# A change to a kernel

A Trainium2 kernel in raw Bass. Each change is traced through the code before it is run; then its result is given, and at the end why.

## The inputs

From the reference program:

~~~python
D_MODEL = 1024
BATCH = 1
SEQ = 256
DEPTH = 2
CONF_WIDTH = 512
CONF_KERNEL = 31
SSM_D_INNER = 1024
SSM_HEADDIM = 64
SSM_HEADS = SSM_D_INNER // SSM_HEADDIM
SSM_GROUPS = 2
SSM_STATE = 128
SSM_CONV = 4
SSM_CHUNK = 128
SSM_XBC = SSM_D_INNER + 2 * SSM_GROUPS * SSM_STATE
ATTN_HEADS = 8
ATTN_HEAD_DIM = 64
ATTN_WIDTH = ATTN_HEADS * ATTN_HEAD_DIM
MOBA_BLOCK = 256
MOBA_TOPK = 3
MOBA_Q_CHUNK = 64
FFN_DENSE = 2816
N_EXPERTS = 8
MOE_TOPK = 2
FFN_EXPERT = 3584
N_BRANCHES = 3
EPS = 1e-6
IN_SPLITS = (2 * CONF_WIDTH, SSM_D_INNER, SSM_XBC, SSM_HEADS, 3 * ATTN_WIDTH, N_BRANCHES * D_MODEL)
IN_WIDTH = 2 * CONF_WIDTH + SSM_D_INNER + SSM_XBC + SSM_HEADS + 3 * ATTN_WIDTH + N_BRANCHES * D_MODEL
kernel_name = 'hybrid_conformer_ssd_moba_moe_block'
~~~

The reference program's inputs, by name, type and shape:

~~~text
x: float32 [1, 256, 1024]
c: float32 [1, 1024]
norm1_w: float32 [2, 1024]
norm2_w: float32 [2, 1024]
ada_w: float32 [2, 1024, 6144]
ada_b: float32 [2, 6144]
w_in: float32 [2, 1024, 8208]
conf_conv_w: float32 [2, 31, 512]
conf_conv_b: float32 [2, 512]
conf_ln_w: float32 [2, 512]
conf_ln_b: float32 [2, 512]
conf_out: float32 [2, 512, 1024]
ssm_conv_w: float32 [2, 4, 1536]
ssm_conv_b: float32 [2, 1536]
ssm_dt_bias: float32 [2, 16]
ssm_A_log: float32 [2, 16]
ssm_D: float32 [2, 16]
ssm_norm_w: float32 [2, 1024]
ssm_out: float32 [2, 1024, 1024]
attn_out: float32 [2, 512, 1024]
mix_out: float32 [2, 1024, 1024]
ffn_w_gate: float32 [1, 1024, 2816]
ffn_w_up: float32 [1, 1024, 2816]
ffn_w_down: float32 [1, 2816, 1024]
moe_router_w: float32 [1, 1024, 8]
moe_router_b: float32 [1, 8]
moe_w_gate: float32 [1, 8, 1024, 3584]
moe_w_up: float32 [1, 8, 1024, 3584]
moe_w_down: float32 [1, 8, 3584, 1024]
final_norm_w: float32 [1024]
~~~

## The kernel

This version passes the check below. Parts that the changes do not touch are left out, as marked.

~~~python
import concourse.bass as bass
from concourse import mybir
from contextlib import ExitStack
P = 128
D_MODEL, SEQ, DEPTH = 1024, 256, 2
KT = D_MODEL // P
TT = SEQ // P
CONF_WIDTH, CONF_TAPS = 512, 31
CT = CONF_WIDTH // P
HEADS_S, GROUPS = 16, 2
DI = 1024
XT = 12
SSM_TAPS = 4
HEADS_A, DH = 8, 64
IN_WIDTH = 8208
DT_COL = 3584
# ... lines 17 to 19 left out
PADC = CONF_TAPS - 1
VAL, GLU, Z, XBC, Q, K, V, GATE = 0, 4, 8, 16, 28, 32, 36, 40
W_CHUNKS = 32
LOOPED = 12
ADA_CHUNKS = 24
ADA_FIRST = 8
SLOTS = 6
ADA_SLOTS = 2
# ... lines 28 to 35 stand in the diff
        order += [("w", l, n) for n in range(W_CHUNKS)]
        order += [("conf", l, a) for a in range(2)] + [("attn", l, a) for a in range(2)]
        order += [("ssm", l, a) for a in range(4)] + [("mix", l, a) for a in range(4)]
        if l == 0:
            for g in range(GD):
                order += [("g", 0, g), ("u", 0, g)] + ([("d", 0, g - 1)] if g else [])
            order += [("d", 0, GD - 1)]
    plan, last, fills, nxt = {}, {}, [0] * SLOTS, 0
    for key in order:
        if key[0] in "gud":
            slot = {"g": 0, "u": 2, "d": 4}[key[0]] + key[2] % 2
        else:
            slot, nxt = nxt % SLOTS, nxt + 1
        fills[slot] += 1
        plan[key] = (slot, fills[slot], last.get(slot))
        last[slot] = key
    return order, plan, last, fills
def trunk(nc, x, c, norm1_w, norm2_w, ada_w, ada_b, w_in, conf_conv_w, conf_conv_b, conf_ln_w, conf_ln_b, conf_out,
          ssm_conv_w, ssm_conv_b, ssm_dt_bias, ssm_A_log, ssm_D, ssm_norm_w, ssm_out, attn_out, mix_out,
          ffn_w_gate, ffn_w_up, ffn_w_down, moe_router_w, moe_router_b, moe_w_gate, moe_w_up, moe_w_down,
          final_norm_w, out):
# ... lines 57 to 62 left out
    with ctx:
        def sb(name, shape, dt=fp32):
            return ctx.enter_context(nc.sbuf_tensor(name, shape, dt))
        def sem(name):
            return ctx.enter_context(nc.semaphore(name))
        ring = sb("ring", [P, SLOTS, 2048])
        proj = sb("proj", [P, 64, SEQ])
        aring = sb("aring", [P, ADA_SLOTS, 2048])
        xT = sb("xT", [P, KT, SEQ])
        hT = sb("hT", [P, KT, SEQ])
        sq = sb("sq", [P, KT, SEQ])
        xc = sb("xc", [P, XT, SEQ])
# ... lines 75 to 77 left out
        b_tm = sb("b_tm", [P, GROUPS, P])
        heads = sb("heads", [P, 1536])
        cbm = sb("cbm", [P, GROUPS, TT, P])
        ident = sb("ident", [P, P])
# ... lines 82 to 86 left out
        pcol = sb("pcol", [P, DEPTH, ROWS])
        cwcol = sb("cwcol", [P, DEPTH, CONF_TAPS * CT])
        swcol = sb("swcol", [P, DEPTH, SSM_TAPS * XT])
        ccol = sb("ccol", [P, KT])
        dcol = sb("dcol", [P, DEPTH, KT])
# ... lines 92 to 99 left out
        dts = sb("dts", [P, 5, TT, HEADS_S])
        acum = sb("acum", [P, TT, HEADS_S])
        dec = sb("dec", [P, 2, HEADS_S])
# ... lines 103 to 107 left out
        ps = ctx.enter_context(nc.psum_tensor("ps", [P, 8, 512], fp32))
        x_in = proj[:, 0:8, :].rearrange("p (t a) n -> p t (a n)", t=TT)
        xs_tm = proj[:, XBC:XBC + 8, :].rearrange("p (t a) n -> p t (a n)", t=TT)
        prev = proj[:, XBC + 8:XBC + 12, :].rearrange("p (g a) n -> p g (a n)", g=GROUPS)
        xdt = proj[:, 0:8, :].rearrange("p (t a) n -> p t (a n)", t=TT)
        xdtd = sq[:, 0:4, :].rearrange("p a n -> p (a n)")
        ao = proj[:, V:V + 4, :]
        ysq = proj[:, Q:Q + 8, :]
        merged = hT
        xg_next = hT
        hm = proj[:, 0:4, :].rearrange("p (b j) n -> p b j n", b=2)
        sil = proj[:, 4:6, :]
        hsm = proj[:, 44:46, 0:P]
        pg_m = proj[:, 6:8, :]
        ysb = proj[:, 8:16, :].rearrange("p (t a) n -> p t (a n)", t=TT)
        xg = proj[:, 16:24, :]
        h_tm = proj[:, 24:32, :].rearrange("p (t a) n -> p t (a n)", t=TT)
        p_m = proj[:, 40:42, :]
# ... lines 126 to 131 stand in the diff
        pT = heads[:, 768:1536].rearrange("p (b n) -> p b n", b=2)
        aacc = proj[:, GATE:GATE + ADA_CHUNKS, :]
        slot_i = sc[:, 0, 0:SEQ].bitcast(i32)
        prow, cwrow, swrow = (v_tm[:, 0:2, 128 * i:128 * i + 128] for i in range(3))
        dall = v_tm[:, 0:2, 384:384 + HEADS_S]
        rt = cdec[:, :, :].rearrange("p a b -> p (a b)")[:, 0:20 * TT * EXPERTS].rearrange(
            "p (i t e) -> p i t e", t=TT, e=EXPERTS)
        gr = xc[:, 0:6, :].rearrange("p (a b) n -> p a b n", a=3)
        full = [sem(f"ring_full{s}") for s in range(SLOTS)]
        x_in_s = sem("x_loaded")
        par_s = [sem(f"params_loaded{l}") for l in range(DEPTH)]
        cst_s = sem("consts_made")
        pcst = sem("pool_step")
        prow_s = sem("param_rows_transposed")
        pcol_s = sem("param_cols_ready")
        ccol_s = sem("c_act_ready")
        xtr_s = sem("x_transposed")
        x_s = sem("x_ready")
        sq_s = sem("norm_squares")
        st_s = sem("norm_sums")
        var_s = sem("norm_var")
# ... lines 153 to 160 stand in the diff
        dtmm_s = sem("dt_mm")
        dtin_s = sem("dt_biased")
        dtexp_s = sem("dt_exp")
        dt_s = sem("dt_ready")
        dtln_s = sem("dt_ln")
        proj_s = sem("proj_mm")
# ... lines 167 to 215 left out
        mg_s = sem("merge_step")
# ... lines 217 to 239 left out
        vst = sem("vector_step")
# ... lines 241 to 270 left out
        def by_size(eng, count, body):
# ... lines 272 to 274 left out
                    return
                with eng.If(count <= SIZES[i]):
                    body(SIZES[i])
                with eng.Else():
                    at(i + 1)
                    eng.nop()
# ... lines 281 to 290 stand in the diff
                if before is not None:
                    sp.wait_ge(*released(before))
                if kind == "w":
                    src, dst = columns(w_in[l], 256 * a + (HEADS_S if 256 * a >= DT_COL else 0), 256), wide(s)
                elif kind == "conf":
                    src, dst = columns(conf_out[l], 512 * a, 512), half(s)
                elif kind == "attn":
                    src, dst = columns(attn_out[l], 512 * a, 512), half(s)
                elif kind == "ssm":
                    src, dst = columns(ssm_out[l], 256 * a, 256), wide(s)
                elif kind == "mix":
                    src, dst = columns(mix_out[l], 256 * a, 256), wide(s)
                elif kind == "g":
                    src, dst = columns(ffn_w_gate[0], 256 * a, 256), wide(s)
                elif kind == "u":
                    src, dst = columns(ffn_w_up[0], 256 * a, 256), wide(s)
                else:
                    src, dst = ffn_w_down[0][256 * a:256 * a + 256, :].rearrange("(j p) n -> p j n", p=P), rows2(s)
                sp.dma_start(dst, src).then_inc(full[s], 16)
            for s in range(6):
                sp.wait_ge(*released(LAST[s]))
            def expert_loads(e, g, b):
                sp.wait_ge(gu_s, e * (2 * GE) + g * 2 + 2 * GD - 2)
                col = g * 256
                sp.dma_start(wide(b), moe_w_gate[ds(e, 1)].rearrange("e (k p) n -> p (e k) n", p=P)[:, :, ds(col, 256)]
                             ).then_inc(full[b], 16)
                sp.dma_start(wide(2 + b), moe_w_up[ds(e, 1)].rearrange("e (k p) n -> p (e k) n", p=P)[:, :, ds(col, 256)]
                             ).then_inc(full[2 + b], 16)
            def expert_down(e, g, b):
                sp.wait_ge(dn_s, e * GE + g + DN0 + GD - 1)
                q = e * GE + g
                sp.dma_start(rows2(4 + b), moe_w_down.rearrange("e r n -> (e r) n")[ds(q * 256, 256), :]
                             .rearrange("(j p) n -> p j n", p=P)).then_inc(full[4 + b], 16)
            with sp.Fori(0, EXPERTS) as e:
# ... lines 325 to 327 left out
                with sp.Fori(1, GE // 2) as i:
# ... lines 329 to 332 left out
            for t in range(TT):
                sp.wait_ge(o_s, 2 * t + 2)
                sp.dma_start(out[0, t * P:(t + 1) * P, :], o_tm[:, t, :]).then_inc(od_s, 16)
            sp.wait_ge(od_s, 16 * TT)
        @block.gpsimd
        def _(pool):
            g = nc.gpsimd
            g.memset(ones[:, :], 1.0).then_inc(pcst, 1)
            g.memset(ident[:, :], 0.0).then_inc(pcst, 1)
# ... lines 342 to 344 left out
            g.affine_select(out=ident[:, :], in_=ident[:, :], compare_op=ALU.not_equal, fill=1.0, base=0,
                            pattern=[[-1, P]], channel_multiplier=1).then_inc(cst_s, 1)
            g.affine_select(out=triu[:, :], in_=ones[:, :], compare_op=ALU.is_ge, fill=0.0, base=0,
                            pattern=[[1, P]], channel_multiplier=-1).then_inc(cst_s, 1)
            g.affine_select(out=striu[:, :], in_=ones[:, :], compare_op=ALU.is_gt, fill=0.0, base=0,
                            pattern=[[1, P]], channel_multiplier=-1).then_inc(cst_s, 1)
            for c0 in (0, 256):
                g.affine_select(out=amask[:, c0:c0 + P], in_=amask[:, c0:c0 + P], compare_op=ALU.is_ge, fill=NEG,
# ... lines 353 to 365 stand in the diff
                return v.rearrange("(m p) -> m p", p=P)
# ... lines 367 to 373 stand in the diff
                yield swrow[0:SSM_TAPS * XT, l, :], ssm_conv_w[l].rearrange("k (m p) -> (k m) p", p=P)
            for l in (layer,):
                yield wdt[:, l, :, :], w_in[l][:, DT_COL:DT_COL + HEADS_S].rearrange("(k p) n -> p k n", p=P)
                yield dtb[:, l, :], ssm_dt_bias[l:l + 1, :].broadcast_to([P, HEADS_S])
                yield alog[:, l, :], ssm_A_log[l:l + 1, :].broadcast_to([P, HEADS_S])
                yield dall[:, l, :], ssm_D[l:l + 1, :].broadcast_to([P, HEADS_S])
            if layer == 0:
# ... lines 381 to 391 stand in the diff
                    last = nc.tensor.transpose(ps[:, m // 2, (m % 2) * SEQ + t * P:(m % 2) * SEQ + (t + 1) * P],
                                               x_in[:, t, m * P:(m + 1) * P], ident[:, :])
# ... lines 394 to 403 stand in the diff
                for k in range(KT):
                    last = mm(ps[:, 2, 0:SEQ], ones[:, :], sq[:, k, :], start=(k == 0), stop=(k == KT - 1))
# ... lines 406 to 412 stand in the diff
                    last = nc.tensor.transpose(ps[:, 3 + q % 2, j * P:(j + 1) * P],
                                               aacc[:, 2 * q + j // 2, (j % 2) * P:(j % 2 + 1) * P], ident[:, :])
                last.then_inc(atr_s, 1)
            def w_chunk(l, n, s, fill):
                pe.wait_ge(full[s], fill)
                for j in range(2):
# ... lines 419 to 422 left out
            def scores(l, h):
                if h >= 2:
                    pe.wait_ge(msk_s, HEADS_A * l + h - 1)
                p0 = DH * (h % 2)
                q, k = proj[p0:p0 + DH, Q + h // 2, :], proj[p0:p0 + DH, K + h // 2, :]
                mm(ps[:, 3 + h % 2, 0:P], q[:, 0:P], k[:, 0:P], start=True, stop=True)
                mm(ps[:, 3 + h % 2, P:P + SEQ], q[:, P:SEQ], k[:, :], start=True, stop=True).then_inc(sc_s, 1)
            def probs_transpose(l, h):
                pe.wait_ge(pr_s, HEADS_A * l + h + 1)
                for i in range(3):
                    last = nc.tensor.transpose(ps[:, 5 + h % 2, i * P:(i + 1) * P], sc[:, h % 2, (0, 1, 2)[i] * P:
                                               ((0, 1, 2)[i] + 1) * P], ident[:, :])
                last.then_inc(ptr_s, 1)
            def pv(l, h):
# ... lines 437 to 439 left out
                c0, p0 = (h // 2) % 2 * SEQ, DH * (h % 2)
                mm(ps[p0:p0 + DH, 7, c0:c0 + SEQ], v_tm[:, 0, h * DH:(h + 1) * DH], pT[:, h % 2, 0:SEQ],
                   start=True, stop=False)
                mm(ps[p0:p0 + DH, 7, c0 + P:c0 + SEQ], v_tm[:, 1, h * DH:(h + 1) * DH], pT[:, h % 2, SEQ:384],
# ... lines 444 to 453 left out
            def y_batch(l, k):
# ... lines 455 to 458 left out
                for r in range(4):
                    h = 4 * hb + r
                    p0, c0 = DH * (h % 2), (r // 2) * SEQ + cc * P
                    dst = ps[p0:p0 + DH, 5 + hb % 2, c0:c0 + P]
                    last = mm(dst, xdt[:, cc, h * DH:(h + 1) * DH], seg[:, k % 2, r, :], start=True, stop=(cc == 0))
                    if cc == 1:
                        last = mm(dst, prev[:, hb // 2, (h % 8) * DH:(h % 8 + 1) * DH], cdec[:, r, :],
                                  start=False, stop=True)
                last.then_inc(y_s, 1)
            def out_pair(l, idx, s, view, kk, cols, rhs):
                pair = 16 * l + idx
                if pair >= 2:
                    pe.wait_ge(mg_s, pair - 1)
# ... lines 472 to 484 left out
            def down(slot, b, n, first, stop):
                for j in range(2):
                    for t in range((n + P - 1) // P):
                        rows = min(P, n - t * P)
                        for hf in range(2):
                            dst = ps[0:rows, 2 + 2 * t + hf, :] if rows > HALF else ps[HALF * hf:HALF * hf + rows, 4, :]
                            last = mm(dst, hm[:, b, j, t * P:t * P + rows],
                                      rows2(slot)[:, j, hf * 512:(hf + 1) * 512],
                                      start=(first and j == 0), stop=(stop and j == 1))
                last.then_inc(dn_s, 1)
            for l in range(DEPTH):
                if l == 0:
                    for q in range(ADA_FIRST // 2):
                        ada_transpose(0, q)
                norm_sums(2 * l)
                for t in range(TT):
                    for k in range(KT):
                        if t == 0:
                            pe.wait_ge(h_s, 2 * KT * l + k + 1)
                        last = mm(ps[:, 2, 256 + t * HEADS_S:256 + (t + 1) * HEADS_S], hT[:, k, t * P:(t + 1) * P],
                                  wdt[:, l, k, :], start=(k == 0), stop=(k == KT - 1))
# ... lines 506 to 516 left out
                pe.wait_ge(cv_s, CV0 + (l + 1) * CT * CONF_TAPS)
                for k in range(CT):
                    last = mm(ps[:, 2, 0:SEQ], ones[:, :], cacc[:, k, :], start=(k == 0), stop=(k == CT - 1))
# ... lines 520 to 523 left out
                if l == 0:
                    for q in range(ADA_FIRST // 2, ADA_CHUNKS // 2):
                        ada_transpose(0, q)
                    pe.wait_ge(ared_s, ADA_CHUNKS // 2)
# ... lines 528 to 610 left out
                pe.wait_ge(mg_s, 16 * l + 12)
# ... lines 612 to 616 left out
                if l == 0:
# ... lines 618 to 632 left out
                    pe.wait_ge(hm_s, HM0 + 2 * GD)
# ... lines 634 to 674 left out
            with pe.Fori(0, EXPERTS) as e:
# ... lines 676 to 678 left out
                def small_expert():
# ... lines 680 to 689 left out
                    def group_down(gi, b, tiles, groups, first, stop):
                        pe.wait_ge(hm_s, tiles + HM0)
                        nc.tensor.transpose(ps[:, 4 + b, 0:P], hsm[:, b, :], ident[:, :]).then_inc(ht_s, 1)
# ... lines 693 to 747 left out
                def prepare(n):
# ... lines 749 to 751 left out
                    for st in range(slot_tiles):
                        for t in range(TT):
                            last = nc.tensor.transpose(ps[:, 6, st * SEQ + t * P:st * SEQ + (t + 1) * P],
                                                       pg_m[:, t, st * P:(st + 1) * P], ident[:, :])
# ... lines 756 to 769 left out
            norm_sums(2 * DEPTH)
            pe.wait_ge(h_s, (2 * DEPTH + 1) * KT)
            for t in range(TT):
                for m in range(KT):
                    last = nc.tensor.transpose(ps[:, 4 + 2 * t + m // 4, (m % 4) * P:(m % 4 + 1) * P],
                                               hT[:, m, t * P:(t + 1) * P], ident[:, :])
# ... lines 776 to 778 left out
        def _(act):
            a_ = nc.scalar.activation
            steps = [0]
            def then_wait(ins):
                steps[0] += 1
                ins.then_inc(ast, 1)
                act.wait_ge(ast, steps[0])
# ... lines 786 to 793 stand in the diff
                act.wait_ge(var_s, ni + 1)
                a_(rs[:, 1, :], rs[:, 0, :], ACT.Sqrt).then_inc(sd_s, 1)
            def shift(ni, factor, shift_cols):
                for m in range(KT):
                    act.wait_ge(nx_s, KT * ni + m + 1)
                    a_(hT[:, m, :], sq[:, m, :], ACT.Identity, bias=shift_cols[:, m:m + 1],
                       scale=factor[:, m:m + 1]).then_inc(h_s, 1)
            def evac(l, n):
                act.wait_ge(proj_s, W_CHUNKS * l + n + 1)
                a_(proj[:, 2 * n:2 * n + 2, :], ps[:, n % 2, :].rearrange("p (a b) -> p a b", a=2),
                   ACT.Copy).then_inc(ev_s, 1)
            def evac_y(n):
                if n == HALF:
                    for hf in range(2):
                        last = a_(ysb[0:HALF, 0, hf * 512:(hf + 1) * 512], ps[HALF * hf:HALF * (hf + 1), 2, :], ACT.Copy)
                    last.then_inc(ye_s, 1)
                    return
                for t in range((n + P - 1) // P):
                    rows = min(P, n - t * P)
                    for hf in range(2):
                        src = ps[0:rows, 2 + 2 * t + hf, :] if rows > HALF else ps[HALF * hf:HALF * hf + rows, 4, :]
                        last = a_(ysb[0:rows, t, hf * 512:(hf + 1) * 512], src, ACT.Copy)
                last.then_inc(ye_s, 1)
            for l in range(DEPTH):
# ... lines 818 to 820 left out
                a_(dts[:, 1, :, :], dts[:, 1, :, :], ACT.Exp, scale=-1.0).then_inc(dtexp_s, 1)
                a_(alog[:, l, :], alog[:, l, :], ACT.Exp).then_inc(dtexp_s, 1)
                act.wait_ge(dtexp_s, 2 * l + 2)
                a_(dts[:, 2, :, :], dts[:, 1, :, :], ACT.Ln, bias=1.0).then_inc(dtln_s, 1)
# ... lines 825 to 827 left out
                a_(proj[:, GLU:GLU + CT, :], proj[:, GLU:GLU + CT, :], ACT.Sigmoid).then_inc(sig_s, 1)
                for n in range(4, 17):
                    evac(l, n)
                for q in range(3):
                    act.wait_ge(xv_s, 3 * l + q + 1)
                    a_(xc[:, 4 * q:4 * q + 4, :], xc[:, 4 * q:4 * q + 4, :], ACT.Silu).then_inc(xsil_s, 1)
                evac(l, 17)
                a_(proj[:, Z:Z + 8, :], proj[:, Z:Z + 8, :], ACT.Silu).then_inc(zs_s, 1)
                act.wait_ge(cx_s, l + 1)
                a_(csq[:, :, :], cacc[:, :, :], ACT.Square).then_inc(csq_s, 1)
# ... lines 838 to 843 left out
                a_(b_tm[:, :, :], ps[:, 7, 0:SEQ].rearrange("p (a b) -> p a b", a=2), ACT.Copy).then_inc(xse_s, 1)
                act.wait_ge(acs_s, l + 1)
                a_(dec[:, 1, :], dec[:, 0, :], ACT.Exp).then_inc(dcy_s, 1)
                evac(l, 19)
                act.wait_ge(cvr_s, l + 1)
                a_(rs[:, 1, :], rs[:, 0, :], ACT.Sqrt).then_inc(csd_s, 1)
# ... lines 850 to 854 left out
                def lmat_exp(k):
# ... lines 856 to 858 left out
                    a_(seg[:, k % 2, :, :], seg[:, k % 2, :, :], ACT.Exp).then_inc(ls_s, 1)
                for i in range(12):
# ... lines 861 to 870 left out
                    if i == 0:
                        for t in range(TT):
                            act.wait_ge(vt_s, 2 * l + t + 1)
                            a_(v_tm[:, t, :], ps[:, 5 + t, :], ACT.Copy).then_inc(vtm_s, 1)
                    if 1 <= i <= 4:
                        for h in (2 * i - 2, 2 * i - 1):
                            act.wait_ge(ptr_s, HEADS_A * l + h + 1)
                            a_(pT[:, h % 2, :], ps[:, 5 + h % 2, 0:384], ACT.Copy).then_inc(pte_s, 1)
                    if i == 4:
                        for g in range(GROUPS):
                            act.wait_ge(stt_s, 2 * l + g + 1)
                            a_(prev[:, g, :], ps[:, 5 + g, :], ACT.Copy).then_inc(prev_s, 1)
# ... lines 883 to 887 left out
                for g in range(GROUPS):
                    act.wait_ge(yz_s, 4 * l + 2 * g + 2)
                    a_(ysq[:, 4 * g:4 * g + 4, :], proj[:, Z + 4 * g:Z + 4 * g + 4, :], ACT.Square).then_inc(gsq_s, 1)
                act.wait_ge(gv_s, l + 1)
                a_(gr[:, 1, :, :], gr[:, 0, :, :], ACT.Sqrt).then_inc(gsd_s, 1)
                norm(2 * l + 1)
                shift(2 * l + 1, acolw[:, 1, :], modc[:, 24:32])
                if l == 0:
                    for T in range(2 * GD):
                        act.wait_ge(gu_s, T + 1)
                        a_(sil[:, T % 2, :], ps[:, T % 2, 0:SEQ], ACT.Silu).then_inc(sil_s, 1)
                    act.wait_ge(dn_s, DN0 + GD)
# ... lines 900 to 906 left out
            a_(rt[:, 8, :, 1:2], rt[:, 8, :, 0:1], ACT.Exp).then_inc(rx_s, 1)
            act.wait_ge(rk_s, 2)
            with act.Fori(0, EXPERTS) as e:
                count = act.value_load(cnt[0:1, ds(e, 1)], min_val=0, max_val=SEQ)
                def expert(n):
                    if n == HALF:
                        with act.Fori(0, GE // 2) as i:
                            for b in range(2):
                                act.wait_ge(gu_s, e * (2 * GE) + i * 4 + 2 * GD + 2 * b + 2)
                                for j in range(2):
                                    a_(sil[:, b, HALF * j:HALF * (j + 1)], ps[:, b, HALF * j:HALF * (j + 1)],
                                       ACT.Silu).then_inc(sil_s, 1)
                        act.wait_ge(dn_s, e * GE + DN0 + GD + GE)
                        evac_y(n)
                        return
                    with act.Fori(0, GE) as i:
                        for j in range(2):
                            act.wait_ge(gu_s, e * (2 * GE) + i * 2 + 2 * GD + j + 1)
                            a_(sil[:, j, 0:n], ps[:, j, 0:n], ACT.Silu).then_inc(sil_s, 1)
                    act.wait_ge(dn_s, e * GE + DN0 + GD + GE)
                    evac_y(n)
                by_size(act, count, expert)
            norm(2 * DEPTH)
            for m in range(KT):
                act.wait_ge(nx_s, KT * 2 * DEPTH + m + 1)
                a_(hT[:, m, :], sq[:, m, :], ACT.Copy, scale=pcol[:, 0, R_FN + m:R_FN + m + 1]).then_inc(h_s, 1)
            for q in range(2 * TT):
                act.wait_ge(fin_s, q + 1)
                a_(o_tm[:, q // 2, (q % 2) * 512:(q % 2 + 1) * 512], ps[:, 4 + q, :], ACT.Copy).then_inc(o_s, 1)
        @block.vector
        def _(dve):
            v = nc.vector
            steps = [0]
            def then_wait(ins):
                steps[0] += 1
                ins.then_inc(vst, 1)
                dve.wait_ge(vst, steps[0])
            for s, n in ((ev_s, 2), (cv_s, CV0), (hm_s, HM0), (dn_s, DN0), (cf_s, CF0)):
                dve.sem_inc(s, n)
# ... lines 946 to 978 stand in the diff
                    v.tensor_reduce(modc[:, 4 * q:4 * q + 4], ps[:, 3 + q % 2, :].rearrange("p (a b) -> p a b", a=4),
                                    AX.X, ALU.add).then_inc(ared_s, 1)
                dve.wait_ge(ared_s, ADA_CHUNKS // 2 * l + q1)
                c0, c1 = 4 * q0, 4 * q1
                then_wait(v.tensor_tensor(modc[:, c0:c1], modc[:, c0:c1], pcol[:, l, R_ADA + c0:R_ADA + c1], ALU.add))
            def factor(l, part):
                s0, w0 = (8, R_N1) if part == 0 else (32, R_N2)
                then_wait(v.scalar_tensor_tensor(acolw[:, part, :], modc[:, s0:s0 + KT], 1.0,
                                                 pcol[:, l, w0:w0 + KT], ALU.add, ALU.mult))
            def rms(ni):
                dve.wait_ge(st_s, ni + 1)
                v.tensor_scalar(rs[:, 0, :], ps[:, 2, 0:SEQ], 1.0 / D_MODEL, EPS, ALU.mult, ALU.add).then_inc(var_s, 1)
                dve.wait_ge(sd_s, ni + 1)
                then_wait(v.reciprocal(rs[:, 2, :], rs[:, 1, :]))
                for m in range(KT):
                    v.tensor_tensor(sq[:, m, :], xT[:, m, :], rs[:, 2, :], ALU.mult).then_inc(nx_s, 1)
            def head_scores(l, h):
# ... lines 996 to 999 left out
                v.scalar_tensor_tensor(sc[:, b, :], ps[:, 3 + b, 0:384], DH ** -0.5, amask[:, :],
                                       ALU.mult, ALU.add).then_inc(msk_s, 1)
                dve.wait_ge(msk_s, n + 1)
                v.reduce_max(smx[:, b, 0, 0:1], sc[:, b, 0:P], AX.X)
                then_wait(v.reduce_max(smx[:, b, 0, 1:2], sc[:, b, P:384], AX.X))
                v.tensor_scalar(smx[:, b, 1, :], smx[:, b, 0, :], -1.0, None, ALU.mult).then_inc(mx_s, 1)
            def head_probs(l, h):
                b, n = h % 2, HEADS_A * l + h
                dve.wait_ge(ex_s, n + 1)
                then_wait(v.reciprocal(smx[:, b, 3, :], smx[:, b, 2, :]))
# ... lines 1010 to 1020 left out
            def lmat(l, k):
                hb, cc = k // 2, k % 2
                dve.wait_ge(ls_s, 8 * l + k + 1)
                if cc:
                    v.tensor_tensor(cdec[:, :, :], cdec[:, :, :], bc(xc[:, 10 + hb // 2, P:SEQ], 4), ALU.mult)
                v.tensor_tensor(seg[:, k % 2, :, :], seg[:, k % 2, :, :], bc(cbm[:, hb // 2, cc, :], 4),
                                ALU.mult).then_inc(lm_s, 1)
            def y_out(l, hb):
                dve.wait_ge(y_s, 8 * l + 2 * hb + 2)
                for j in range(2):
                    m = 2 * hb + j
                    last = v.scalar_tensor_tensor(xc[:, m, :], xc[:, m, :], dcol[:, l, m:m + 1],
                                                  ps[:, 5 + hb % 2, j * SEQ:(j + 1) * SEQ], ALU.mult, ALU.add)
                then_wait(last)
                z = proj[:, Z + 2 * hb:Z + 2 * hb + 2, :]
                v.tensor_tensor(z, xc[:, 2 * hb:2 * hb + 2, :], z, ALU.mult).then_inc(yz_s, 1)
            def residual(l, idx, first_col):
                for j in range(2):
                    m = 2 * idx + j
                    last = v.scalar_tensor_tensor(xT[:, m, :], ps[:, idx % 2, j * SEQ:(j + 1) * SEQ],
# ... lines 1041 to 1050 stand in the diff
                dve.wait_ge(dtmm_s, l + 1)
                then_wait(v.tensor_tensor(dts[:, 0, :, :], ps[:, 2, 256:288].rearrange("p (a b) -> p a b", a=2),
                                          bc(dtb[:, l, :], TT), ALU.add))
                then_wait(v.tensor_scalar(dts[:, 3, :, :], dts[:, 0, :, :], -1.0, None, ALU.mult))
                v.tensor_tensor(dts[:, 1, :, :], dts[:, 0, :, :], dts[:, 3, :, :], ALU.max).then_inc(dtin_s, 1)
                dve.wait_ge(dtln_s, l + 1)
# ... lines 1057 to 1065 stand in the diff
                    v.memset(cpad[:, :, 0:PADC], 0.0)
                then_wait(v.tensor_tensor(cpad[:, :, PADC:], proj[:, VAL:VAL + CT, :], proj[:, GLU:GLU + CT, :], ALU.mult))
                for m in range(CT):
                    v.tensor_scalar(cacc[:, m, :], cpad[:, m, 0:SEQ], cwcol[:, l, m:m + 1],
                                    pcol[:, l, R_CB + m:R_CB + m + 1], ALU.mult, ALU.add).then_inc(cv_s, 1)
                C0 = CV0 + l * CT * CONF_TAPS
                with dve.Fori(1, CONF_TAPS) as k:
                    for m in range(CT):
# ... lines 1074 to 1082 stand in the diff
                        sh = SSM_TAPS - 1 - tap
                        for m in range(4 * q, 4 * q + 4):
                            w = swcol[:, l, tap * XT + m:tap * XT + m + 1]
                            if sh == 0:
                                last = v.tensor_scalar(xc[:, m, :], proj[:, XBC + m, :], w,
                                                       pcol[:, l, R_SB + m:R_SB + m + 1], ALU.mult, ALU.add)
                            else:
                                last = v.scalar_tensor_tensor(xc[:, m, sh:], proj[:, XBC + m, 0:SEQ - sh], w,
                                                              xc[:, m, sh:], ALU.mult, ALU.add)
                        if sh < SSM_TAPS - 1:
                            then_wait(last)
                    last.then_inc(xv_s, 1)
                dve.wait_ge(cm_s, l + 1)
# ... lines 1096 to 1103 stand in the diff
                then_wait(v.tensor_copy(acum[:, :, :], ps[:, 2, 336:368].rearrange("p (a b) -> p a b", a=2)))
                v.tensor_tensor(dec[:, 0, :], ps[:, 2, 368:384], acum[:, 0, :], ALU.subtract).then_inc(acs_s, 1)
                dve.wait_ge(cvar_s, l + 1)
                v.tensor_scalar(rs[:, 0, :], ps[:, 2, 0:SEQ], 1.0 / CONF_WIDTH, EPS, ALU.mult, ALU.add).then_inc(cvr_s, 1)
                dve.wait_ge(csd_s, l + 1)
                then_wait(v.reciprocal(rs[:, 2, :], rs[:, 1, :]))
                v.tensor_tensor(cacc[:, :, :], cacc[:, :, :], bc(rs[:, 2, :], CT), ALU.mult).then_inc(cn_s, 1)
# ... lines 1111 to 1114 left out
                for i in range(1, 5):
# ... lines 1116 to 1119 left out
                    if i == 1:
                        for t in range(TT):
                            last = v.tensor_tensor(xdt[:, t, :].rearrange("p (h d) -> p h d", d=DH),
                                                   xs_tm[:, t, :].rearrange("p (h d) -> p h d", d=DH),
                                                   dts[:, 3, t, :].unsqueeze(2).broadcast_to([P, HEADS_S, DH]), ALU.mult)
                        then_wait(last)
                        dve.wait_ge(dcy_s, l + 1)
                        v.tensor_tensor(xdtd.rearrange("p (h d) -> p h d", d=DH),
                                        xdt[:, 0, :].rearrange("p (h d) -> p h d", d=DH),
                                        dec[:, 1, :].unsqueeze(2).broadcast_to([P, HEADS_S, DH]), ALU.mult).then_inc(xd_s, 1)
# ... lines 1130 to 1139 left out
                for idx in range(4):
                    dve.wait_ge(om_s, 16 * l + idx + 1)
                    v.tensor_tensor(merged[:, 2 * idx:2 * idx + 2, :], ps[:, idx % 2, :].rearrange("p (a b) -> p a b", a=2),
                                    proj[:, GATE + 2 * idx:GATE + 2 * idx + 2, :], ALU.mult).then_inc(mg_s, 1)
                dve.wait_ge(gst_s, l + 1)
                v.tensor_scalar(gr[:, 0, :, :], ps[:, 7, :].rearrange("p (a b) -> p a b", a=2), 1.0 / 512, EPS,
                                ALU.mult, ALU.add).then_inc(gv_s, 1)
                dve.wait_ge(gsd_s, l + 1)
                then_wait(v.reciprocal(gr[:, 2, :, :], gr[:, 1, :, :]))
                for m in range(KT):
                    last = v.scalar_tensor_tensor(proj[:, Z + m, :], proj[:, Z + m, :], pcol[:, l, R_SN + m:R_SN + m + 1],
                                                  gr[:, 2, m // 4, :], ALU.mult, ALU.mult)
                last.then_inc(gn_s, 1)
                for idx, g0 in [(i, GATE + 16) for i in range(4)] + [(i, GATE + 8) for i in range(4)]:
                    n = 4 + idx + (4 if g0 == GATE + 8 else 0)
                    dve.wait_ge(om_s, 16 * l + n + 1)
                    g = proj[:, g0 + 2 * idx:g0 + 2 * idx + 2, :]
                    then_wait(v.tensor_tensor(g, ps[:, idx % 2, :].rearrange("p (a b) -> p a b", a=2), g, ALU.mult))
                    v.tensor_tensor(merged[:, 2 * idx:2 * idx + 2, :], merged[:, 2 * idx:2 * idx + 2, :], g,
                                    ALU.add).then_inc(mg_s, 1)
                for idx in range(4):
                    dve.wait_ge(om_s, 16 * l + 12 + idx + 1)
                    last = residual(l, idx, 16)
                    last.then_inc(mg_s, 1)
                dve.wait_ge(mg_s, 16 * (l + 1))
                dve.sem_inc(x_s, 1)
                rms(2 * l + 1)
                if l == 0:
                    for T in range(2 * GD):
                        g = T // 2
                        dve.wait_ge(sil_s, T + 1)
# ... lines 1171 to 1178 stand in the diff
                                               ALU.mult, ALU.add).then_inc(cf_s, 1)
                    dve.wait_ge(cf_s, CF0 + KT)
                    dve.sem_inc(x_s, 1)
                    modulation(1, 0, ADA_CHUNKS // 2)
            R = [rt[:, i, :, :] for i in range(20)]
            dve.wait_ge(lg_s, 1)
            then_wait(v.tensor_tensor(R[0], ps[:, 0, 0:16].rearrange("p (a b) -> p a b", a=2), bc(rb[:, :], TT), ALU.add))
            then_wait(v.tensor_scalar(R[1], bc(slot_f[:, 0:EXPERTS], TT), -1.0, float(EXPERTS), ALU.mult, ALU.add))
            logits = R[0]
            for pick, (m_, mask_) in enumerate(((2, 10), (3, 11))):
                then_wait(v.tensor_reduce(rt[:, m_, :, 0:1], logits, AX.X, ALU.max))
                then_wait(v.tensor_tensor(R[4], logits, rt[:, m_, :, 0:1].broadcast_to([P, TT, EXPERTS]), ALU.is_equal))
                then_wait(v.tensor_tensor(R[5], R[4], R[1], ALU.mult))
                then_wait(v.tensor_reduce(rt[:, 6, :, 0:1], R[5], AX.X, ALU.max))
                then_wait(v.tensor_tensor(R[mask_], R[1], rt[:, 6, :, 0:1].broadcast_to([P, TT, EXPERTS]), ALU.is_equal))
                if pick == 0:
                    then_wait(v.scalar_tensor_tensor(R[7], R[10], NEG, logits, ALU.mult, ALU.add))
                    logits = R[7]
            v.tensor_tensor(R[12], R[10], R[11], ALU.add).then_inc(mk_s, 1)
            v.tensor_tensor(rt[:, 8, :, 0:1], rt[:, 3, :, 0:1], rt[:, 2, :, 0:1], ALU.subtract).then_inc(re_s, 1)
            dve.wait_ge(rx_s, 1)
            then_wait(v.tensor_scalar(rt[:, 8, :, 2:3], rt[:, 8, :, 1:2], 1.0, None, ALU.add))
            then_wait(v.reciprocal(rt[:, 8, :, 3:4], rt[:, 8, :, 2:3]))
            then_wait(v.tensor_tensor(rt[:, 8, :, 4:5], rt[:, 8, :, 1:2], rt[:, 8, :, 3:4], ALU.mult))
            then_wait(v.tensor_tensor(R[13], R[10], rt[:, 8, :, 3:4].broadcast_to([P, TT, EXPERTS]), ALU.mult))
            then_wait(v.tensor_tensor(R[14], R[11], rt[:, 8, :, 4:5].broadcast_to([P, TT, EXPERTS]), ALU.mult))
            then_wait(v.tensor_tensor(gate9[:, :, 0:EXPERTS], R[13], R[14], ALU.add))
            dve.wait_ge(cum_s, 1)
            v.tensor_copy(cntf[0:1, 0:EXPERTS], ps[0:1, 1, 16:24])
            then_wait(v.scalar_tensor_tensor(R[15], ps[:, 1, 0:16].rearrange("p (a b) -> p a b", a=2), 1.0, R[12],
                                             ALU.add, ALU.mult))
            v.tensor_copy(cnt[:, :], cntf[:, :]).then_inc(rk_s, 1)
            v.tensor_scalar(key9[:, :, 0:EXPERTS], R[15], -1.0, None, ALU.add).then_inc(rk_s, 1)
# ... lines 1212 to 1221 left out
            with dve.Fori(0, EXPERTS) as e:
# ... lines 1223 to 1287 left out
                for m in range(KT):
                    dve.wait_ge(c_s, e * PER + C1 + 2 + KT + m)
                    v.scalar_tensor_tensor(xT[:, m, :], ps[:, 6 + (m + 1) % 2, 0:SEQ], modc[:, 40 + m:41 + m],
                                           xT[:, m, :], ALU.mult, ALU.add).then_inc(cf_s, 1)
            dve.wait_ge(cf_s, CF0 + C1 + PER * EXPERTS)
            dve.sem_inc(x_s, 1)
# ... lines 1294 to 1312 left out
~~~

## The check

Each version is built for the chip and then run in the instruction-level simulator with its race detector on. The run must end, and the outputs must be finite and agree with the reference within bounds. A version can fail by a data race, a semaphore race, a deadlock, NaN or inf, wrong values, a read of memory that it has not written, or a refusal by the build. The simulator fills memory that was never written with NaN and refuses most reads of bytes that still belong to an earlier tile.

## Change 1, to the kernel above

~~~diff
--- before.py
+++ after.py
@@ -28,8 +28,8 @@
 HALF = 64
 SIZES = (HALF, 128, 160, 192, 256)
 GD, GE = FFN_DENSE // 256, FFN_EXPERT // 256
-R_N1, R_N2, R_ADA, R_CB, R_LW, R_LB, R_SB, R_SN, R_FN, R_C = 0, 8, 16, 64, 68, 72, 76, 88, 96, 104
-ROWS = 112
+R_N1, R_N2, R_ADA, R_CB, R_LW, R_LB, R_SB, R_SN, R_FN = 0, 8, 16, 64, 68, 72, 76, 88, 96
+ROWS = 104
 def ring_plan():
     order = []
     for l in range(DEPTH):
@@ -126,6 +126,10 @@
         pgT = proj[:, 42:44, :]
         o_tm = proj[:, 48:56, :].rearrange("p (t a) n -> p t (a n)", t=TT)
         csq = cpad[:, :, 0:SEQ]
+        crow = b_tm[0:KT, 0, :]
+        ada_first = ([aring[:, i, :] for i in range(ADA_SLOTS)]
+                     + [proj[:, 8 * i:8 * i + 8, :].rearrange("p a n -> p (a n)") for i in range(1, 5)]
+                     + [xc[:, 0:8, :].rearrange("p a n -> p (a n)"), aring[:, 0, :]])
         seg = heads[:, 0:1024].rearrange("p (b r n) -> p b r n", b=2, r=4)
         cdec = heads[:, 1024:1536].rearrange("p (r n) -> p r n", r=4)
         sc = heads[:, 0:768].rearrange("p (b n) -> p b n", b=2)
@@ -153,8 +157,13 @@
         sd_s = sem("norm_sd")
         nx_s = sem("normed_tiles")
         h_s = sem("h_ready")
+        c_in_s = sem("c_loaded")
+        ctr_s = sem("c_transposed")
+        afirst = [sem(f"ada_first_loaded{i}") for i in range(ADA_FIRST)]
         afull = [sem(f"ada_ring_full{s}") for s in range(ADA_SLOTS)]
         aacc_s = sem("ada_partial_ready")
+        apool_s = sem("ada_partial_ready_pool")
+        pstep = sem("pool_ada_step")
         atr_s = sem("ada_transposed")
         ared_s = sem("ada_reduced")
         mod_s = sem("mod_ready")
@@ -281,10 +290,17 @@
             at(0)
         @block.sync
         def _(sp):
-            sp.dma_start(x_in[:, 0, :], x[0, 0:P, :]).then_inc(x_in_s, 16)
-            sp.dma_start(x_in[:, 1, :], x[0, P:2 * P, :]).then_inc(x_in_s, 16)
             def columns(w, col, width):
                 return w[:, col:col + width].rearrange("(k p) n -> p k n", p=P)
+            sp.dma_start(crow, c[0].rearrange("(m p) -> m p", p=P)).then_inc(c_in_s, 16)
+            for a in range(ADA_FIRST):
+                if a == 4:
+                    sp.dma_start(x_in[:, 0, :], x[0, 0:P, :]).then_inc(x_in_s, 16)
+                    sp.dma_start(x_in[:, 1, :], x[0, P:2 * P, :]).then_inc(x_in_s, 16)
+                if a == ADA_FIRST - 1:
+                    sp.wait_ge(aacc_s, 1)
+                sp.dma_start(ada_first[a].rearrange("p (k n) -> p k n", k=KT), columns(ada_w[0], 256 * a, 256)
+                             ).then_inc(afirst[a], 16)
             for key in ORDER:
                 kind, l, a = key
                 s, _, before = PLAN[key]
@@ -353,13 +369,36 @@
                                 base=0, pattern=[[-1, P]], channel_multiplier=1).then_inc(cst_s, 1)
             g.tensor_copy(slot_f[:, :], slot_i[:, :]).then_inc(cst_s, 1)
             g.memset(cpad[:, :, :], 0.0).then_inc(cst_s, 1)
-            for n in range(DEPTH * ADA_CHUNKS):
-                l, a = n // ADA_CHUNKS, n % ADA_CHUNKS
-                if n >= ADA_SLOTS:
-                    pool.wait_ge(aacc_s, n - ADA_SLOTS + 1)
-                g.dma_start(aring[:, n % ADA_SLOTS, :].rearrange("p (k n) -> p k n", k=KT),
+            def ada_load(n):
+                i = n - ADA_FIRST
+                l, a, slot = n // ADA_CHUNKS, n % ADA_CHUNKS, (n + 1) % ADA_SLOTS
+                if i < ADA_SLOTS:
+                    pool.wait_ge(aacc_s, (2, ADA_FIRST)[i])
+                else:
+                    pool.wait_ge(apool_s, i - ADA_SLOTS + 1)
+                g.dma_start(aring[:, slot, :].rearrange("p (k n) -> p k n", k=KT),
                             ada_w[l][:, 256 * a:256 * a + 256].rearrange("(k p) n -> p k n", p=P)
-                            ).then_inc(afull[n % ADA_SLOTS], 16)
+                            ).then_inc(afull[slot], 16)
+            steps = 0
+            for n in range(ADA_FIRST, ADA_FIRST + ADA_SLOTS):
+                ada_load(n)
+            pool.wait_ge(ccol_s, 1)
+            for n in range(ADA_FIRST, DEPTH * ADA_CHUNKS):
+                a, slot = n % ADA_CHUNKS, (n + 1) % ADA_SLOTS
+                if n == ADA_CHUNKS:
+                    pool.wait_ge(mg_s, 12)
+                pool.wait_ge(afull[slot], 16 * ((n - ADA_FIRST) // ADA_SLOTS + 1))
+                w = aring[:, slot, :].rearrange("p (k n) -> p k n", k=KT)
+                last = g.tensor_scalar(aacc[:, a, :], w[:, 0, :], ccol[:, 0:1], None, ALU.mult)
+                for k in range(1, KT):
+                    last.then_inc(pstep, 1)
+                    steps += 1
+                    pool.wait_ge(pstep, steps)
+                    last = g.scalar_tensor_tensor(aacc[:, a, :], w[:, k, :], ccol[:, k:k + 1], aacc[:, a, :],
+                                                  ALU.mult, ALU.add)
+                last.then_inc(apool_s, 1)
+                if n + ADA_SLOTS < DEPTH * ADA_CHUNKS:
+                    ada_load(n + ADA_SLOTS)
         CONSTS = 7
         def param_loads(layer):
             def rows(v):
@@ -367,7 +406,7 @@
             for l in (layer,):
                 for src, r in ((norm1_w[l], R_N1), (norm2_w[l], R_N2), (ada_b[l], R_ADA), (conf_conv_b[l], R_CB),
                                (conf_ln_w[l], R_LW), (conf_ln_b[l], R_LB), (ssm_conv_b[l], R_SB),
-                               (ssm_norm_w[l], R_SN), (final_norm_w, R_FN), (c[0], R_C)):
+                               (ssm_norm_w[l], R_SN), (final_norm_w, R_FN)):
                     v = rows(src)
                     yield prow[r:r + v.shape[0], l, :], v
                 yield cwrow[0:CONF_TAPS * CT, l, :], conf_conv_w[l].rearrange("k (m p) -> (k m) p", p=P)
@@ -381,11 +420,13 @@
                 return
             yield rw[:, :, :], moe_router_w[0].rearrange("(k p) n -> p k n", p=P)
             yield rb[:, :], moe_router_b[0:1, :].broadcast_to([P, EXPERTS])
-        N_PARAMS = [16, 16 + 2]
+        N_PARAMS = [15, 15 + 2]
         @block.tensor
         def _(pe):
             mm = nc.tensor.matmul
             pe.wait_ge(cst_s, CONSTS)
+            pe.wait_ge(c_in_s, 16)
+            nc.tensor.transpose(ps[:, 7, 0:KT], crow, ident[0:KT, 0:KT]).then_inc(ctr_s, 1)
             pe.wait_ge(x_in_s, 32)
             for m in range(KT):
                 for t in range(TT):
@@ -394,10 +435,10 @@
             last.then_inc(xtr_s, 1)
             for l in range(DEPTH):
                 pe.wait_ge(par_s[l], 16 * N_PARAMS[l])
-                nc.tensor.transpose(ps[:, 4 + l, 0:ROWS], prow[0:ROWS, l, :], ident[0:ROWS, 0:ROWS])
-                nc.tensor.transpose(ps[:, 4 + l, 128:128 + CONF_TAPS * CT], cwrow[0:CONF_TAPS * CT, l, :],
+                nc.tensor.transpose(ps[:, 5 + l, 0:ROWS], prow[0:ROWS, l, :], ident[0:ROWS, 0:ROWS])
+                nc.tensor.transpose(ps[:, 5 + l, 128:128 + CONF_TAPS * CT], cwrow[0:CONF_TAPS * CT, l, :],
                                     ident[0:CONF_TAPS * CT, 0:CONF_TAPS * CT])
-                nc.tensor.transpose(ps[:, 4 + l, 256:256 + SSM_TAPS * XT], swrow[0:SSM_TAPS * XT, l, :],
+                nc.tensor.transpose(ps[:, 5 + l, 256:256 + SSM_TAPS * XT], swrow[0:SSM_TAPS * XT, l, :],
                                     ident[0:SSM_TAPS * XT, 0:SSM_TAPS * XT]).then_inc(prow_s, 1)
             def norm_sums(ni):
                 pe.wait_ge(sq_s, ni + 1)
@@ -406,7 +447,10 @@
                 last.then_inc(st_s, 1)
             def ada_transpose(l, q):
                 n = ADA_CHUNKS // 2 * l + q
-                pe.wait_ge(aacc_s, ADA_CHUNKS * l + 2 * q + 2)
+                if l == 0 and 2 * q < ADA_FIRST:
+                    pe.wait_ge(aacc_s, 2 * q + 2)
+                else:
+                    pe.wait_ge(apool_s, ADA_CHUNKS * l + 2 * q + 2 - ADA_FIRST)
                 if n >= 2:
                     pe.wait_ge(ared_s, n - 1)
                 for j in range(4):
@@ -786,8 +830,9 @@
             for l in range(DEPTH):
                 for dst, src in param_loads(l):
                     act.dma_start(dst, src).then_inc(par_s[l], 16)
-            act.wait_ge(pcol_s, 1)
-            a_(ccol[:, :], pcol[:, 0, R_C:R_C + KT], ACT.Silu).then_inc(ccol_s, 1)
+                if l == 0:
+                    act.wait_ge(ctr_s, 1)
+                    a_(ccol[:, :], ps[:, 7, 0:KT], ACT.Silu).then_inc(ccol_s, 1)
             def norm(ni):
                 act.wait_ge(x_s, ni + 1)
                 a_(sq[:, :, :], xT[:, :, :], ACT.Square).then_inc(sq_s, 1)
@@ -946,33 +991,25 @@
             v.memset(key9[:, :, EXPERTS:EXPERTS + 1], -1.0)
             v.memset(gate9[:, :, EXPERTS:EXPERTS + 1], 0.0)
             then_wait(v.memset(cntf[:, :], 0.0))
-            dve.wait_ge(xtr_s, 1)
-            for b in range(4):
-                last = v.tensor_copy(xT[:, 2 * b:2 * b + 2, :], ps[:, b, :].rearrange("p (a b) -> p a b", a=2))
-            last.then_inc(x_s, 1)
-            for l in range(DEPTH):
-                dve.wait_ge(prow_s, l + 1)
-                v.tensor_copy(pcol[:, l, :], ps[:, 4 + l, 0:ROWS])
-                v.tensor_copy(cwcol[:, l, :], ps[:, 4 + l, 128:128 + CONF_TAPS * CT])
-                v.tensor_copy(swcol[:, l, :], ps[:, 4 + l, 256:256 + SSM_TAPS * XT]).then_inc(pcol_s, 1)
-                dve.wait_ge(par_s[l], 16 * N_PARAMS[l])
-                for hh in range(2):
-                    p0 = DH * hh
-                    v.tensor_copy(dcol[p0:p0 + DH, l, :], dall[p0:p0 + DH, l, hh:HEADS_S:2])
             dve.wait_ge(ccol_s, 1)
             def bc(ap, n):
                 return ap.unsqueeze(1).broadcast_to([P, n, ap.shape[-1]])
-            def ada_chunk(l, a):
-                n = ADA_CHUNKS * l + a
-                dve.wait_ge(afull[n % ADA_SLOTS], 16 * (n // ADA_SLOTS + 1))
-                w = aring[:, n % ADA_SLOTS, :].rearrange("p (k n) -> p k n", k=KT)
-                then_wait(v.tensor_scalar(aacc[:, a, :], w[:, 0, :], ccol[:, 0:1], None, ALU.mult))
-                for k in range(1, KT):
-                    ins = v.scalar_tensor_tensor(aacc[:, a, :], w[:, k, :], ccol[:, k:k + 1], aacc[:, a, :],
-                                                 ALU.mult, ALU.add)
-                    if k < KT - 1:
-                        then_wait(ins)
-                ins.then_inc(aacc_s, 1)
+            def ada_pair(a):
+                for k in range(KT):
+                    for i in (a, a + 1):
+                        w = ada_first[i].rearrange("p (k n) -> p k n", k=KT)[:, k, :]
+                        if k == 0:
+                            dve.wait_ge(afirst[i], 16)
+                            ins = v.tensor_scalar(aacc[:, i, :], w, ccol[:, 0:1], None, ALU.mult)
+                        else:
+                            dve.wait_ge(vst, steps[0] - 1)
+                            ins = v.scalar_tensor_tensor(aacc[:, i, :], w, ccol[:, k:k + 1], aacc[:, i, :],
+                                                         ALU.mult, ALU.add)
+                        if k < KT - 1:
+                            steps[0] += 1
+                            ins.then_inc(vst, 1)
+                        else:
+                            ins.then_inc(aacc_s, 1)
             def modulation(l, q0, q1):
                 for q in range(q0, q1):
                     dve.wait_ge(atr_s, ADA_CHUNKS // 2 * l + q + 1)
@@ -1041,10 +1078,25 @@
                                                   modc[:, first_col + m:first_col + m + 1], xT[:, m, :],
                                                   ALU.mult, ALU.add)
                 return last
+            ada_pair(0)
+            ada_pair(2)
+            dve.wait_ge(xtr_s, 1)
+            for b in range(4):
+                last = v.tensor_copy(xT[:, 2 * b:2 * b + 2, :], ps[:, b, :].rearrange("p (a b) -> p a b", a=2))
+            last.then_inc(x_s, 1)
+            ada_pair(4)
+            ada_pair(6)
+            for l in range(DEPTH):
+                dve.wait_ge(prow_s, l + 1)
+                v.tensor_copy(pcol[:, l, :], ps[:, 5 + l, 0:ROWS])
+                v.tensor_copy(cwcol[:, l, :], ps[:, 5 + l, 128:128 + CONF_TAPS * CT])
+                v.tensor_copy(swcol[:, l, :], ps[:, 5 + l, 256:256 + SSM_TAPS * XT]).then_inc(pcol_s, 1)
+                dve.wait_ge(par_s[l], 16 * N_PARAMS[l])
+                for hh in range(2):
+                    p0 = DH * hh
+                    v.tensor_copy(dcol[p0:p0 + DH, l, :], dall[p0:p0 + DH, l, hh:HEADS_S:2])
             for l in range(DEPTH):
                 if l == 0:
-                    for a in range(ADA_FIRST):
-                        ada_chunk(0, a)
                     modulation(0, 0, ADA_FIRST // 2)
                 factor(l, 0)
                 rms(2 * l)
@@ -1057,9 +1109,6 @@
                 then_wait(v.scalar_tensor_tensor(dts[:, 3, :, :], dts[:, 0, :, :], 0.0, dts[:, 2, :, :], ALU.max, ALU.add))
                 v.scalar_tensor_tensor(dts[:, 4, :, :], dts[:, 3, :, :], -1.0, bc(alog[:, l, :], TT),
                                        ALU.mult, ALU.mult).then_inc(dt_s, 1)
-                if l == 0:
-                    for a in range(ADA_FIRST, 14):
-                        ada_chunk(0, a)
                 dve.wait_ge(sig_s, l + 1)
                 if l:
                     dve.wait_ge(cvar_s, l)
@@ -1074,9 +1123,6 @@
                         dve.wait_ge(cv_s, k * CT + C0 + m + 1 - CT)
                         v.scalar_tensor_tensor(cacc[:, m, :], cpad[:, m, ds(k, SEQ)], cwcol[:, l, ds(k * CT + m, 1)],
                                                cacc[:, m, :], ALU.mult, ALU.add).then_inc(cv_s, 1)
-                if l == 0:
-                    for a in range(14, 21):
-                        ada_chunk(0, a)
                 for q in range(3):
                     dve.wait_ge(ev_s, 2 + W_CHUNKS * l + XBC // 2 + 2 * q + 2)
                     for tap in range(SSM_TAPS - 1, -1, -1):
@@ -1096,8 +1142,6 @@
                 then_wait(v.tensor_scalar(rs[:, 2, :], ps[:, 2, 0:SEQ], 1.0 / CONF_WIDTH, None, ALU.mult))
                 v.tensor_tensor(cacc[:, :, :], cacc[:, :, :], bc(rs[:, 2, :], CT), ALU.subtract).then_inc(cx_s, 1)
                 if l == 0:
-                    for a in range(21, ADA_CHUNKS):
-                        ada_chunk(0, a)
                     modulation(0, ADA_FIRST // 2, ADA_CHUNKS // 2)
                 factor(l, 1)
                 dve.wait_ge(ac_s, l + 1)
@@ -1171,8 +1215,6 @@
                         dve.wait_ge(dn_s, g + 1)
                         v.tensor_tensor(hm[:, g % 2, T % 2, :], sil[:, T % 2, :], ps[:, T % 2, SEQ:2 * SEQ],
                                         ALU.mult).then_inc(hm_s, 1)
-                        for a in range(ADA_CHUNKS * T // (2 * GD), ADA_CHUNKS * (T + 1) // (2 * GD)):
-                            ada_chunk(1, a)
                     for m in range(KT):
                         dve.wait_ge(c_s, m + 1)
                         v.scalar_tensor_tensor(xT[:, m, :], ps[:, 6 + m % 2, 0:SEQ], modc[:, 40 + m:41 + m], xT[:, m, :],
~~~

### Trace

1. The diff in order.
- Rows: `R_C` goes, `ROWS` 112 to 104.
- Views: `crow` on b_tm partitions 0-7. `ada_first` has eight 2048-column views: aring 0, aring 1, proj 8-15, 16-23, 24-31, 32-39, xc 0-7, aring 0 again.
- Semaphores `c_in_s`, `ctr_s`, `afirst[8]`, `apool_s`, `pstep`.
- SP: c, chunks 0-3, x, chunks 4-6, then chunk 7 behind `aacc_s >= 1`.
- Pool: `ada_load` and the chunk arithmetic for n = 8..47.
- Param list loses c; `N_PARAMS` 15 and 17.
- PE: c transpose into bank 7; param transposes move from banks 4, 5 to 5, 6; `ada_transpose` waits on `aacc_s` or `apool_s`.
- ACT: ccol from bank 7, between the two layers' param loads.
- DVE: `ada_chunk` becomes `ada_pair`; pairs 0 and 2 precede the xT copies, pairs 4 and 6 follow them; later `ada_chunk` calls go.

2. Params. Rows sources: norm1, norm2, ada_b, conv_b, ln_w, ln_b, ssm_b, ssm_norm, final = 9; plus cwrow, swrow = 11; plus wdt, dtb, alog, dall = 15. Layer 1 adds rw, rb = 17. R_FN 96 + 8 = 104 = ROWS. Closed.

3. c path. c[0] has 1024 values, giving [8, 128]; `crow` is [8, 128]; PE waits `c_in_s` 16, transposes to bank 7 columns 0-7, and ACT reads after `ctr_s` 1. The [128, 8] result matches ccol. DVE and Pool both wait `ccol_s` 1. Every byte has a writer before its reader.

4. Can the borrowed proj and xc bytes be overwritten while DVE still reads them? x_in is proj 0-7, disjoint from 8-39. aacc starts at proj 40. `evac` into proj needs `proj_s`, hence hT, hence `nx_s`, which DVE increments after all four pairs. xc is first rewritten by DVE far later. This closes.

5. Ring hand-over. Chunk 7 reuses aring 0 after `aacc_s >= 1`, incremented by chunk 0's final instruction. Pool n = 8 has slot 9 % 2 = 1 and waits `aacc_s` 2 (chunk 1 finished); n = 9 has slot 0 and waits 8 (chunk 7 finished). The `afull` values are 16 for n = 8 and 9, 32 for n = 10. For n = 10, i = 2, waiting `apool_s >= 1`: chunk 8 done, same slot 1. Last load n = 47, i = 39, waits 38: chunk 45 done, slot 0. Good throughout.

6. Pool arithmetic. Within a chunk, each op increments `pstep` and is waited for before the next: 7 steps per chunk, 280 in all. Operands are SBUF fp32, so no PSUM rule is touched. Layer 1 at n = 24 waits `mg_s` 12; layer 0's gate products are the first twelve merge steps, so proj 40-63 is free of them. PE asks for `apool_s` 2 at (0, 4) and 24 + 22 + 2 - 8 = 40 at (1, 11), the exact total. Pool's `mg_s` 12 wait needs only PE work issued before PE asks for layer 1's counts, and layer 0's counts need only chunks before n = 24, so no cycle appears. The Trainium skill does not say whether GpSimd has a scalar-tensor-tensor form; the printed lines give no refusal.

7. `ada_pair(0)` by hand, with S0 = `steps[0]` on entry.
- k = 0: i = 0 increments to S0+1, i = 1 to S0+2.
- k = 1, i = 0: `dve.wait_ge(vst, steps[0] - 1)` waits S0+1, its own predecessor; steps becomes S0+3. i = 1 waits S0+2, its predecessor. Correct.
- Middle, k = 4: steps is S0+8; i = 0 waits S0+7, its k = 3 increment; i = 1 waits S0+8. Correct.
- k = 6 leaves steps at S0+14: i = 0 gave S0+13, i = 1 gave S0+14.
- k = 7, i = 0: waits S0+13, correct. It takes the else branch, `ins.then_inc(aacc_s, 1)`, leaving steps unchanged.
- k = 7, i = 1: again waits S0+13. Its predecessor, which wrote `aacc[:, 1, :]`, increments to S0+14.

8. Is the k = 7, i = 1 read of `aacc[:, 1, :]` ordered by anything else? The instruction between them signals only `aacc_s`, and DVE does not wait for it. The Trainium skill's Vector engine page says the DRAIN does not make a same-engine read-after-write safe. It also reports that an intervening DVE op removed the observed stale read, so values may come out right, yet no semaphore stands between write and read. The same shape repeats in pairs 2, 4 and 6. By contrast, the passing code waited on k = 6 through `then_wait` before k = 7. This is an unordered read and write of aacc on every schedule.

9. PSUM bank 3. x transposes fill banks m // 2 = 0..3, bank 3 holding m = 6, 7. DVE reads it in the `b` = 3 copy, after `ada_pair(2)`, hence after `aacc_s` reaches 4. PE, after the param transposes (which wait only on DMA counts), runs `ada_transpose(0, 0)`: `pe.wait_ge(aacc_s, 2)`, no `ared_s` wait for n = 0, and writes `ps[:, 3 + q % 2, ...]` = bank 3. Does any wait place it after the copy? `aacc_s` 2 is met before the copies, and ACT's param loads wait only for `ctr_s`. Nothing orders them. Formerly `aacc_s` rose only after the xT copies, so moving the pairs removed that edge. If PE gets there first, xT also takes wrong values; late param DMAs could hide this in time.

10. Other banks: q = 1 uses bank 4, with no early reader left since params moved to 5 and 6; q = 2 waits `ared_s` 1; `norm_sums` on bank 2 needs `x_s`. Bank 7's next writers follow hT work that follows ccol through ACT order. These close.

11. Weighing. The missing wait at k = 7 of each pair's second chunk comes first in time and depends on no timing; the bank 3 overlap is a second unordered pair. Both are memory accesses lacking an edge, and the race detector should report the aacc one first. Remaining doubt is whether the detector takes in-order DVE neighbours with one op between as ordered; the bank 3 pair would then still stand. The forecast is a data race.

Verdict before the run: it fails with a data race (chance of passing: 7 in 100).

### Result

The version was refused by the build.

~~~text
ValueError: I-457: Engine Pool is invalid for TensorScalarPtr instruction. Must be DVE. A scalar_tensor_tensor runs only on the Vector engine (DVE), and the compiler refuses the program. Use nc.vector.scalar_tensor_tensor
  line 1352, in kernel: trunk(nc, *args, out)
  line 353, in trunk: @block.gpsimd
  line 397, in _: last = g.scalar_tensor_tensor(aacc[:, a, :], w[:, k, :], ccol[:, k:k + 1], aacc[:, a, :],
~~~

## Trying a fix

The build refuses line 397: a `scalar_tensor_tensor` on Pool lowers to TensorScalarPtr, which must run on DVE. The change set this off by giving chunks 8 to 47 to Pool with DVE's multiply-add; `g.tensor_scalar`, traced before it, drew no refusal. Step 6 left the form open. Pool needs operations it has: the landed slot is multiplied by a broadcast `ccol` in place, then its eight pieces are added by halves, the last sum into `aacc`. That needs no scratch memory and keeps the work on Pool, where moving it back to DVE would undo the change. Two faults hidden by the refusal are mended too: the short `vst` wait of steps 7 and 8, and bank 3 of step 9, which needs `x_s` 1 before PE reuses it.

~~~diff
--- before.py
+++ after.py
@@ -390,11 +390,11 @@
                 pool.wait_ge(afull[slot], 16 * ((n - ADA_FIRST) // ADA_SLOTS + 1))
                 w = aring[:, slot, :].rearrange("p (k n) -> p k n", k=KT)
-                last = g.tensor_scalar(aacc[:, a, :], w[:, 0, :], ccol[:, 0:1], None, ALU.mult)
-                for k in range(1, KT):
+                last = g.tensor_tensor(w, w, ccol[:, :].unsqueeze(2).broadcast_to([P, KT, 256]), ALU.mult)
+                for m in (4, 2, 1):
                     last.then_inc(pstep, 1)
                     steps += 1
                     pool.wait_ge(pstep, steps)
-                    last = g.scalar_tensor_tensor(aacc[:, a, :], w[:, k, :], ccol[:, k:k + 1], aacc[:, a, :],
-                                                  ALU.mult, ALU.add)
+                    dst = w[:, 0:m, :] if m > 1 else aacc[:, a:a + 1, :]
+                    last = g.tensor_tensor(dst, w[:, 0:m, :], w[:, m:2 * m, :], ALU.add)
                 last.then_inc(apool_s, 1)
                 if n + ADA_SLOTS < DEPTH * ADA_CHUNKS:
@@ -539,4 +539,5 @@
             for l in range(DEPTH):
                 if l == 0:
+                    pe.wait_ge(x_s, 1)
                     for q in range(ADA_FIRST // 2):
                         ada_transpose(0, q)
@@ -1003,5 +1004,5 @@
                             ins = v.tensor_scalar(aacc[:, i, :], w, ccol[:, 0:1], None, ALU.mult)
                         else:
-                            dve.wait_ge(vst, steps[0] - 1)
+                            dve.wait_ge(vst, steps[0] - 1 if k < KT - 1 or i == a else steps[0])
                             ins = v.scalar_tensor_tensor(aacc[:, i, :], w, ccol[:, k:k + 1], aacc[:, i, :],
                                                          ALU.mult, ALU.add)
~~~

Both Pool operations are plain `tensor_tensor`. Each chunk takes three `pstep` waits, 120 in all, so the in-place writes are finished before `apool_s` frees the slot for its next load. At k = 7 the second chunk now waits S0+14. The `x_s` wait follows the param transposes, and the xT copies need only work that PE has already issued, so no cycle arises. Risks are Pool's acceptance of the broadcast operand, the changed order of summation and left-out lines. Chance of passing: 77 in 100.

The patched version passed the check.

The run confirms that the build takes the Pool `tensor_tensor` forms and that the whole version passes in the simulator; it was not run on a chip. The patch cures the fault for the check. No run tested the `vst` and `x_s` hunks alone. The `x_s` wait also holds back `ada_transpose(0, 1)`, which writes bank 4. "need only work that PE has already issued": the copies also follow `ccol_s` and four `afirst` loads.

## Why change 1 failed

The rule is the build's own: a `scalar_tensor_tensor` belongs to the Vector engine alone, whatever its operands and waits. It applies when the call is built, at n = 8 and k = 1, before any semaphore or value matters. The passing kernel was protected because `ada_chunk` issued the same multiply-add through `v`, which is `nc.vector`.

On a chip. The build refuses this version, so no program exists and nothing reaches a chip.

The trace in hindsight. Step 6 went wrong. It reached the call and wrote that "the printed lines give no refusal", taking fp32 SBUF operands as enough. Whether Pool may run this instruction was left open and then counted as accepted. Every `scalar_tensor_tensor` printed in the passing kernel is on `nc.vector`, and this change is the first to put one on `nc.gpsimd`. That called for the engine question to carry weight in step 11, which ranked only races, although a refusal by the build precedes them all.

Steps 7 to 9 hold: the last wait of each pair's second chunk is one count short, and bank 3 has no edge between the xT copy and `ada_transpose(0, 0)`. The patched version mends both. Whether the detector would have reported either was not run.

To carry over. When a change moves arithmetic from the Vector engine to Pool, check each instruction form for its legality on Pool before tracing any wait; `scalar_tensor_tensor` is refused there, while the `tensor_tensor` multiply and add passed.
